# Two-layer backbone: gMLP, gated linear attention, and product-key expert layers

A Trainium2 kernel in Tile, and a series of changes to it. Each change is traced through the code, then its result is given.

Layer 0 mixes tokens with `gmlp` and layer 1 with `gla`; each is followed by an expert layer whose `Front` scores and selects experts, writes dense weights for the blocks in `DENSE` to `w_dram` through one-hot matmuls, and leaves the blocks in `GATHER` to row gathers. Most TensorE work of `gmlp` and `gla` is cut into `Unit` objects: a `run` issues matmuls or transposes into one-bank PSUM tiles (`mm`, `tr`) and returns a `post`, which `run_units` keeps in `posts` and calls later to empty those tiles on ScalarE and VectorE. Large operands are split into a high and a low float32r half. The framework orders conflicting accesses to a tile by their order in the code and inserts the semaphores; a tile's slot is free again when all accesses to the tile are done. Inside `tc.manual_schedule` the named engines keep the order in which the code issues their instructions.

## The inputs

The reference program's inputs, by name, type and shape:

~~~text
x: float32 [1, 512, 1024]
c: float32 [1, 1024]
ctx: float32 [1, 256, 1024]
c_ctx: float32 [1024]
w_mod: float32 [2, 1024, 6144]
b_mod: float32 [2, 6144]
ln_g: float32 [2, 2, 1024]
ln_b: float32 [2, 2, 1024]
a_w_in: float32 [1, 1024, 2048]
a_norm_g: float32 [1, 1024]
a_norm_b: float32 [1, 1024]
a_w_s: float32 [1, 8, 128, 128]
a_b_s: float32 [1, 8, 128]
a_w_out: float32 [1, 1024, 1024]
b_w_in: float32 [1, 1024, 3104]
b_w_gate: float32 [1, 2, 16, 512]
b_gate_bias: float32 [1, 2, 512]
b_gn_g: float32 [1, 1024]
b_w_out: float32 [1, 1024, 1024]
p_w_q: float32 [2, 1024, 1024]
p_keys: float32 [2, 2, 128, 64]
p_u: float32 [2, 16384, 1024]
p_v: float32 [2, 16384, 1024]
~~~

## The kernel

This version passes the check below. Parts that the changes do not touch are left out, as marked.

~~~python
from contextlib import ExitStack
import concourse.bass as bass
import concourse.tile as tile
from concourse import mybir
from concourse.masks import make_identity
from concourse._compat import with_exitstack
F32 = mybir.dt.float32
FR = mybir.dt.float32r
BF = mybir.dt.bfloat16
I32 = mybir.dt.int32
U32 = mybir.dt.uint32
AF = mybir.ActivationFunctionType
OP = mybir.AluOpType
AX = mybir.AxisListType
D = 1024
P = 128
KO = D // P
SEQ = 512
CTX = 256
T = SEQ + CTX
NE = 16384
NI = NE // P
ALPHA = 4.0 ** 0.25
EPS = 1e-5
NEG = -3.0e38
CAND = [16 // (a + 1) for a in range(16)]
OFF = [sum(CAND[:a]) for a in range(17)]
NCAND = OFF[16]
KINDS = "AAPAAPAA"
LAGW = 4
LATE = (5,)
SELRATE = 0.5
SB = 4
TB = 32
DENSE = {0: (0, 1, 2, 3), 1: (0, 1, 2)}
GATHER = {0: (4, 5), 1: (3,)}
@with_exitstack
def tile_backbone(ctx: ExitStack, tc: tile.TileContext, A, out, dbg=None):
    nc = tc.nc
    def pool(es, name, bufs, psum=False, side=None):
        if psum:
            return es.enter_context(tc.tile_pool(name=name, bufs=bufs, space=bass.MemoryType.PSUM, reuse_waits="tile"))
        return es.enter_context(tc.tile_pool(name=name, bufs=bufs, reuse_waits="tile", side=side))
# ... lines 44 to 47 left out
    def mm_tile():
        return ph["mm"].tile([P, 512], F32, name="mm")
    def tr_tile():
        return ph["tr"].tile([P, 512], F32, name="tr")
# ... lines 52 to 54 left out
    ident = const.tile([P, P], F32, name="ident")
    make_identity(nc, ident)
    nhalf = const.tile([P, 1], F32, name="nhalf")
    nc.vector.memset(nhalf, -0.5)
    iota = const.tile([P, P], F32, name="iota")
    nc.gpsimd.iota(iota, pattern=[[1, P]], base=0, channel_multiplier=0, allow_small_or_imprecise_dtypes=True)
    keys = const.tile([P, 2 * P], F32, name="keys")
# ... lines 62 to 70 left out
    def row_tile(p, src, tag):
        t = p.tile([P, D], F32, name=tag)
        nc.sync.dma_start(t, bcast(src))
        return t
    def split(src, hi, lo, hi_eng=None, lo_eng=None):
        hi_eng, lo_eng = hi_eng or nc.scalar, lo_eng or nc.vector
        if hi_eng is nc.scalar:
            nc.scalar.copy(hi, src)
        else:
            hi_eng.tensor_copy(hi, src)
        lo_eng.tensor_tensor(lo, src, hi.bitcast(F32), op=OP.subtract)
# ... lines 82 to 87 left out
    def load_raw(src):
        ts = []
        for h in range(2):
            t = ph["raw"].tile([P, KO // 2, 256], F32, name="raw")
# ... lines 92 to 94 left out
    class Weights:
        def __init__(self, src):
            self.src, self.raw, self.t = src, {}, {}
        def load(self, q):
            self.raw[q] = load_raw(self.src[:, q * 256:(q + 1) * 256])
        def split(self, q, lo=None):
            raw = self.raw.pop(q)
            hi = ph["whl"].tile([P, KO, 256], FR, name="whi")
            lw = ph["whl"].tile([P, KO, 256], FR, name="wlo")
            for h in range(2):
                split(raw[h], hi[:, h * 4:h * 4 + 4, :], lw[:, h * 4:h * 4 + 4, :], lo_eng=(lo or (nc.gpsimd, nc.gpsimd))[h])
            self.t[q] = (hi, lw)
        def tile(self, q):
            if q not in self.t:
                self.load(q)
                self.split(q)
            return self.t[q]
        def cols(self, k, c):
            return [t[:, k, (c % 2) * P:(c % 2 + 1) * P] for t in self.tile(c // 2)]
        def rows(self, k, q):
            return [t[:, k, :] for t in self.tile(q)]
    class Unit:
        def __init__(self, us, run, w=None, q=None, raw=None, flush=False):
            self.us, self.run, self.w, self.q, self.src = us, run, w, q, raw
            self.loaded = self.ready = False
            self.flush = flush
        def load(self):
            if self.w is not None:
                self.w.load(self.q)
            elif self.src is not None:
                self.raw = load_raw(self.src)
    def run_units(units, filler, ahead=2, bufs=2):
        posts, count = [], [0]
        def fetch(n):
# ... lines 129 to 148 left out
        while posts:
            posts = [p for p in [p() for p in posts] if p]
    def natural(ps, act, b, w, n):
        for q in range(2):
            mm3(ps[:, q * 256:(q + 1) * 256], KO, lambda k: [a[:, k, b * P:(b + 1) * P] for a in act],
                lambda k: w.rows(k, n * 2 + q))
    def natural_q(ps, act, b, w, q):
        mm3(ps, KO, lambda k: [a[:, k, b * P:(b + 1) * P] for a in act], lambda k: w.rows(k, q))
    def transposed(ps, w, c, act):
        mm3(ps, KO, lambda k: w.cols(k, c), lambda k: [a[:, k, :] for a in act])
    ones = const.tile([1, 2], F32, name="ones")
    nc.vector.memset(ones, 1.0)
    scT = const.tile([P, KO, 2], F32, name="scT")
    nc.sync.dma_start(scT, A["ccT"])
    nc.scalar.activation(scT, scT, AF.Silu)
    mcol = const.tile([P, 2, 4, KO, 2], F32, name="mcol")
    COLS = {0: 0, 1: 1, 3: 2, 4: 3}
    def mod_unit(l, j, q):
        sl = slice(j * D + q * 256, j * D + (q + 1) * 256)
        def run(u, half=None):
            if half in (None, 0):
                u.mrow = ph["mw"].tile([2, 256], F32, name="mrow")
                u.ps = mm_tile()
                brow = ph["mw"].tile([1, 256], F32, name="brow")
                nc.sync.dma_start(brow, A["b_mod"][l:l + 1, sl])
                nc.tensor.matmul(u.ps[:2, :256], ones, brow, start=True, stop=False)
            for k in range(KO) if half is None else range(half * 4, half * 4 + 4):
                nc.tensor.matmul(u.ps[:2, :256], scT[:, k, :], u.raw[k // 4][:, k % 4, :],
                                 start=False, stop=(k == KO - 1))
            return post if half in (None, 1) else None
        def post():
            nc.scalar.activation(unit.mrow, unit.ps[:2, :256], AF.Copy, bias=1.0 if j in (1, 4) else 0.0)
            if j not in (0, 1):
                nc.sync.dma_start(m_dram[l, j, :, q * 256:(q + 1) * 256], unit.mrow)
            if j not in COLS:
                return None
            pc = tr_tile()
            for k in range(2):
                nc.tensor.matmul(pc[:, k * 2:k * 2 + 2], unit.mrow[:, k * P:(k + 1) * P],
                                 ident[:2, :2], start=True, stop=True)
            def post2():
                nc.scalar.copy(mcol[:, l, COLS[j], q * 2:q * 2 + 2].rearrange("p k s -> p (k s)"), pc[:, :4])
            return post2
        unit = Unit(3.4, run, raw=A["w_mod"][l, :, sl])
        return unit
    def modulation(units):
        units = list(units)
        for n, u in enumerate(units):
            for m in units[n:n + 3]:
                if not m.loaded:
                    m.load()
                    m.loaded = True
            u.run(u, 0)
            yield 1
            p = u.run(u, 1)
            yield 1
            p = p()
            if p:
                yield 1
                p()
    def col(l, j, k, s):
        return mcol[:, l, COLS[j], k, s:s + 1]
    def ln_stats(x, n, width):
        mv = stat.tile([P, n, 2], F32, name="mv")
        sub = max(1, width // 512)
        w = width // sub
        for i in range(n):
            bs = stat.tile([P, 2, 6], F32, name="bs")
# ... lines 217 to 219 left out
        rs = stat.tile([P, n], F32, name="rs")
# ... lines 221 to 223 left out
        return mv, rs
    def layer_norm(dst, x, g, b):
        mv, rs = ln_stats(x, 1, D)
        nc.vector.scalar_tensor_tensor(dst, x, mv[:, 0, 0:1], g, op0=OP.subtract, op1=OP.mult)
        nc.vector.scalar_tensor_tensor(dst, dst, rs, b, op0=OP.mult, op1=OP.add)
    def residual_norm(dst, t, x, mix, g, lg, lb):
        for n in range(2):
            sl = slice(n * 512, (n + 1) * 512)
            nc.vector.tensor_mul(t[:, sl], mix[n], g[:, sl])
        nc.vector.scalar_tensor_tensor(t, x, ALPHA, t, op0=OP.mult, op1=OP.add)
        layer_norm(dst, t, lg, lb)
    def transpose_block(dst, src, n=KO, evac=None):
        for k4 in range(0, n, 4):
            pt = tr_tile()
# ... lines 238 to 240 left out
    ENG = mybir.EngineType
    ALL = {ENG.PE, ENG.DVE, ENG.Activation, ENG.Pool}
    PAIRS = {0: ((0, 1), (2, 3), (4, 5)), 1: ((0, 1), (2, 3))}
    def selection(l, b, sc, wk, wk2, res):
        tv = wk2.tile([P, 8, 2, 16], F32, name="tv")
        ti = wk2.tile([P, 8, 2, 16], U32, name="ti")
# ... lines 247 to 259 left out
        tib = wk.tile([P, 8, 2, 16], BF, name="tib")
        nc.vector.tensor_copy(tib.rearrange("p a b c -> p (a b c)"), ti.rearrange("p a b c -> p (a b c)"))
        cs = wk.tile([P, 8, NCAND], F32, name="cs")
# ... lines 263 to 269 left out
        ts = wk.tile([P, 8, 16], F32, name="ts")
        tp = wk.tile([P, 8, 16], U32, name="tp")
# ... lines 272 to 274 left out
        w = wk2.tile([P, 8, 16], F32, name="wts")
        nc.vector.tensor_tensor(w, ts, ts[:, :, 0:1].to_broadcast([P, 8, 16]), op=OP.subtract)
        nc.scalar.activation(w, w, AF.Exp)
        pos = wk.tile([P, P], F32, name="pos")
        nc.vector.tensor_copy(pos, tp.rearrange("p a b -> p (a b)"))
        ab = wk.tile([P, 2, P], F32, name="ab")
        tail = wk.tile([P, P], F32, name="tail")
        nc.vector.tensor_scalar(tail, pos, float(OFF[8]), 0.0, op0=OP.subtract, op1=OP.max)
        def passed(a):
            st = wk2.tile([P, P], F32, name="st")
# ... lines 285 to 296 left out
        isel = wk2.tile([P, 2, P], F32, name="isel")
        for p in range(2):
            for h4 in range(2):
                hs = slice(h4 * 4, h4 * 4 + 4)
                oh = wk2.tile([P, 4, 16, 16], BF, name="oh", bufs=1)
                oh2 = wk2.tile([P, 4, 16, 8], BF, name="oh2", bufs=1)
# ... lines 303 to 309 left out
        sm = wk2.tile([P, 8], F32, name="sm")
# ... lines 311 to 314 left out
        if b in GATHER[l]:
            idx = ph["keep"].tile([P, P], I32, name=f"idx{b}")
            wt = ph["keep"].tile([P, P], F32, name=f"wt{b}")
            f = wk.tile([P, P], F32, name="pos")
# ... lines 319 to 323 left out
    def dense_prep(b, sel, wk2):
# ... lines 325 to 329 left out
        pT = wk2.tile([P, 4, P], F32, name="pT")
# ... lines 331 to 333 left out
    def dense_weights(l, b, pT, wk2, flight, kinds):
        bi = DENSE[l].index(b)
        def group(t0, kind):
            oj = wk2.tile([P, 4, P], F32, name="oj", bufs=LAGW + 2)
            oi = wk2.tile([P, 4, P], F32, name="oi", bufs=LAGW + 2)
            i1, i2, w4, n1 = [pT[:, q, t0:t0 + 4] for q in range(4)]
            grid = iota[:, None, :].to_broadcast([P, 4, P])
            def wide(a):
                return a[:, :, None].to_broadcast([P, 4, P])
            nc.vector.tensor_tensor(oj, wide(i2), grid, op=OP.is_equal)
            nc.gpsimd.tensor_tensor(oj, oj, wide(w4), op=OP.mult)
            if kind == "V":
                nc.vector.tensor_tensor(oi, wide(i1), grid, op=OP.is_equal)
            elif kind == "P":
                for t in range(4):
                    nc.gpsimd.tensor_scalar(oi[:, t, :], iota, i1[:, t:t + 1], None, op0=OP.is_equal)
            else:
                for t in range(4):
                    nc.scalar.activation(oi[:, t, :], iota, AF.Abs, bias=n1[:, t:t + 1])
                o = oi.rearrange("p t i -> p (t i)")
                nc.scalar.activation(o, o, AF.Relu, bias=1.0, scale=-1.0)
            return oj, oi
        def finish(oj, oi, stg, t32, t4):
            ps = mm_tile()
            for t in range(4):
                nc.tensor.matmul(ps[:, t * P:(t + 1) * P], oj[:, t, :], oi[:, t, :], start=True, stop=True)
            nc.scalar.copy(stg[:, :, t4 * 4:t4 * 4 + 4], ps.rearrange("p (t i) -> p i t", t=4))
            if t4 == TB // 4 - 1:
                nc.sync.dma_start(w_dram[l][bi * (P // TB) + t32].rearrange("g p n -> p g n"),
                                  stg.rearrange("p (g i) t -> p g (i t)", g=NI // SB))
        for t32 in range(P // TB):
            stg = wk2.tile([P, NI, TB], F32, name="stg")
            for t4 in range(TB // 4):
                new = group(t32 * TB + t4 * 4, kinds[t4])
                flight.append((finish, (*new, stg, t32, t4)))
                yield
    class Front:
        def __init__(self, l, es):
            self.l, self.es = l, es
            self.blocks = DENSE[l] + GATHER[l]
            self.sc, self.sel, self.done, self.scp = {}, {}, set(), {}
            self.wk = pool(es, f"pf{l}", 1, side="right")
            self.wk2 = pool(es, f"pg{l}", 2, side="right")
# ... lines 377 to 379 left out
            self.credit, self.limit, self.spent = 0.0, 0, 0.0
        def room(self, es, blocks, side="right"):
            p = pool(es, f"sc{self.l}_{blocks[0]}", 1, side=side)
            for b in blocks:
                self.scp[b] = p
        def choose(self):
            for b in self.blocks:
                yield from selection(self.l, b, self.sc[b], self.wk, self.wk2, self.sel)
                self.done.add(b)
        def select(self, us):
            self.credit += us
            while self.credit > 0 and len(self.done) < self.limit:
                c = next(self.steps, 0.0)
                self.credit -= c
                self.spent += c
            self.credit = min(self.credit, 0.0)
        def q_units(self, pair, act):
            l, w = self.l, Weights(A["p_w_q"][self.l])
            def unit(h2i):
                def run(u):
# ... lines 400 to 402 left out
                    def post():
                        qT = self.wk2.tile([P, 2, 2 * P], F32, name="qT")
                        nc.scalar.copy(qT.rearrange("p k t -> p (k t)"), ps)
                        pss = []
                        for bi, b in enumerate(pair):
                            if h2i == 0:
                                self.sc[b] = self.scp[b].tile([P, 16, P], F32, name=f"sc{b}")
# ... lines 410 to 423 left out
        def weights(self, fill, ready):
            l, blocks = self.l, self.blocks
            with ExitStack() as e3:
# ... lines 427 to 433 left out
                def drain(n):
                    while len(flight) > n:
                        f, args = flight.pop(0)
                        f(*args)
                total = 32 * len(DENSE[l])
                rate = left / (total - 12)
                step, start = 0, None
                for n, b in enumerate(DENSE[l]):
                    while b not in self.done:
                        self.spent += next(self.steps)
                    if b not in prep:
                        prep[b] = dense_prep(b, self.sel, w2)
                    nxt = DENSE[l][n + 1] if n + 1 < len(DENSE[l]) else None
                    for t, _ in enumerate(dense_weights(l, b, prep[b], w2, flight, KINDS)):
                        step += 1
                        drain(LAGW)
                        self.select(rate)
                        if step % 3:
                            next(fill, None)
# ... lines 453 to 467 left out
    def load_u(l, i):
        up, Ur, Ui = ph["u"]
        if i < NI:
            Ur[i] = up.tile([P, KO * P], F32, name="uraw")
            nc.sync.dma_start(Ur[i], A["uT"][l, i])
    def split_u(i):
        up, Ur, Ui = ph["u"]
        if i < NI:
            uh = up.tile([P, KO * P], FR, name="uh", bufs=3)
            ul = up.tile([P, KO * P], FR, name="ul", bufs=3)
# ... lines 478 to 488 left out
    def peer_main(l, hT, after):
        nd = len(DENSE[l])
        TT = nd * P
        with ExitStack() as es:
# ... lines 493 to 500 left out
            acc = [accp.tile([P, D], F32, name=f"acc{i}") for i in range(nd)]
            utab, vtab = [A[n].rearrange("l e d -> (l e) d") for n in ("p_u", "p_v")]
            LAG = 4
            zs = {b: ph["keep"].tile([P, P], F32, name=f"z{b}") for b in GATHER[l]}
            def fetch(kind, b, e):
                if kind == 2 and e == 0:
                    gst["h2"] = accp.tile([P, D], F32, name="gh2")
                    nc.sync.dma_start(gst["h2"], x1_dram[l, b])
                g = gath.tile([P, D], F32, name="g")
# ... lines 510 to 518 left out
            def consume(kind, b, e, g):
# ... lines 520 to 531 left out
                if e == 0:
                    gst["acc"] = accp.tile([P, D], F32, name="gacc")
# ... lines 534 to 552 left out
            def load_wt(s):
                if s < NI // SB:
                    wt[s] = gp.tile([P, TT // TB, SB, TB], F32, name="wt")
                    nc.sync.dma_start(wt[s].rearrange("p g i t -> p g (i t)"),
                                      w_dram[l][:, s].rearrange("g p n -> p g n"))
            def load_v(i):
                if i < NI:
                    Vr[i] = gp.tile([P, D], F32, name="vraw")
                    nc.sync.dma_start(Vr[i], A["p_v"][l, i * P:(i + 1) * P])
            def split_v(i):
                if i < NI:
                    vh = vp.tile([P, D], FR, name="vh")
                    vl = vp.tile([P, D], FR, name="vl")
                    split(Vr[i], vh, vl, lo_eng=nc.vector)
                    Vi[i] = (vh, vl)
            def z_unit(i):
                ps = pz.tile([P, 512], F32, name="z")
# ... lines 570 to 572 left out
                g = gp.tile([P, TT], F32, name="gz")
                nc.scalar.activation(g, ps[:, :TT], AF.Gelu_apprx_tanh)
                def post():
                    gv = g.rearrange("p (a t) -> p a t", t=TB)
                    nc.vector.tensor_mul(gv, gv, wt[i // SB][:, :, i % SB, :])
                    ah = ap.tile([P, TT], FR, name="ah")
                    al = ap.tile([P, TT], FR, name="al")
                    split(g, ah, al)
                    Ai[i] = (ah, al)
                return post
            def v_unit(s, tt):
                ts_ = slice(tt * P, (tt + 1) * P)
                po = [pv.tile([P, 512], F32, name="v") for _ in range(2)]
# ... lines 586 to 591 left out
                def post():
                    for n in range(2):
                        d = acc[tt][:, n * 512:(n + 1) * 512]
                        if s == 0:
                            nc.vector.tensor_copy(d, po[n])
                        else:
                            nc.vector.tensor_add(d, d, po[n])
# ... lines 599 to 638 left out
    def peer_end(l, blocks, emit):
        with ExitStack() as es:
# ... lines 641 to 645 left out
            for b in blocks:
                x1 = wk.tile([P, D], F32, name="x1")
                f = wk.tile([P, D], F32, name="f")
                t = wk.tile([P, D], F32, name="t")
# ... lines 650 to 652 left out
                emit(b, x1)
    def block_done(l, b, x1, wk2, dst):
        nc.sync.dma_start(x1_dram[l, b], x1)
        to_hT(l, 4, 3, stream(b), x1, dst, wk2)
    def to_hT(l, js, jb, s, x, dst, wk2):
        hi, lo = dst
        def evac(k4, pt):
            f = wk2.tile([P, 4, P], F32, name="hf", bufs=1)
# ... lines 661 to 665 left out
    def h_tiles(which):
        n = SEQ if which == "l" else CTX
        p = hpool if which == "l" else ph["hc"]
        return [p.tile([P, KO, n], FR, name=f"h{which}{q}") for q in "hl"]
    def block_of(ht, b):
        o = (b if b < 4 else b - 4) * P
        return [t[:, :, o:o + P] for t in ht]
    def gmlp(ef, eq, front):
        h = {"l": h_tiles("l"), "c": h_tiles("c")}
        def act(pair, ht):
            o = 0 if pair[0] >= 4 else pair[0] * P
            return [t[:, :, o:o + 2 * P] for t in ht["c" if pair[0] >= 4 else "l"]]
# ... lines 678 to 683 left out
        wsT = we.tile([P, 8, P], F32, name="wsT")
        nc.sync.dma_start(wsT, A["wsT"])
        bias = we.tile([P, 8, P], F32, name="bias")
        ngb = we.tile([P, 2, KO], F32, name="ngb")
        nc.sync.dma_start(ngb, A["norm_gb"])
        ones_sq = we.tile([P, P], F32, name="ones_sq")
# ... lines 690 to 700 left out
        def x_part(pair, k4):
# ... lines 702 to 704 left out
            f = wk2.tile([P, D], F32, name="v").rearrange("p (k t) -> p k t", k=4)
            nc.sync.dma_start(f, src[k4 * P:(k4 + 4) * P, t0:t0 + 2 * P].rearrange("(k p) t -> p k t", p=P))
            def post():
                for k in range(4):
                    nc.scalar.activation(f[:, k, :], f[:, k, :], AF.Identity,
                                         scale=col(0, 1, k4 + k, s), bias=col(0, 0, k4 + k, s))
                split(f, hi[:, k4:k4 + 4, :], lo[:, k4:k4 + 4, :], hi_eng=nc.vector)
# ... lines 712 to 717 left out
                    def post():
                        r = p()
                        return chain(r) if r else m
# ... lines 721 to 724 left out
        U = {}
        def u_part(pair, k4):
            if pair[0] == 0:
                return U[0][:, k4:k4 + 4, :]
            o = (pair[0] - 2) * P
            return U[1 + k4 // 4][:, :, o:o + 2 * P]
        def u_unit(g, w, q):
            def run(u):
                if g == 0:
                    if q == 0:
                        U[0] = we.tile([P, 4, 4 * P], F32, name="u", bufs=2).rearrange("p a (b t) -> p (a b) t", b=2)
# ... lines 736 to 740 left out
                if q % 2 == 0:
                    U[1 + q // 2] = we.tile([P, 4, 4 * P], F32, name="u", bufs=2)
                pss = []
                for c in range(2):
                    ps = mm_tile()
                    for i, pair in enumerate(((2, 3), (4, 5))):
                        transposed(ps[:, i * 256:(i + 1) * 256], w, q * 2 + c, act(pair, h))
                    pss.append(ps)
                def post():
                    for c in range(2):
                        nc.scalar.activation(U[1 + q // 2][:, (q % 2) * 2 + c, :], pss[c], AF.Gelu_apprx_tanh)
                return post
            return Unit(5.2 if g == 0 else 10.4, run, w, q)
        V, X = {}, {}
        def v_unit(pair, w, q):
            def run(u):
                if q == 0:
                    for b in pair:
                        V[b] = wk2.tile([P, D], F32, name="v")
                ps = mm_tile()
                a = act(pair, h)
                for i in range(2):
                    natural_q(ps[:, i * 256:(i + 1) * 256], a, i, w, q)
                def post():
                    for i, b in enumerate(pair):
                        nc.scalar.activation(V[b][:, q * 256:(q + 1) * 256], ps[:, i * 256:(i + 1) * 256],
                                             AF.Gelu_apprx_tanh)
                    if q == 3:
                        for b in pair:
                            mv, rs = ln_stats(V[b], 1, D)
                            nc.vector.tensor_scalar(V[b], V[b], mv[:, 0, 0:1], rs, op0=OP.subtract, op1=OP.mult)
                return post
            return Unit(5.2, run, w, q)
        def s_unit(pair, i):
            b = pair[i]
            def run(u):
                pss = []
                for h4 in range(2):
                    ps = mm_tile()
                    for hh in range(4):
                        c = h4 * 4 + hh
                        nc.tensor.matmul(ps[:, hh * P:(hh + 1) * P], V[b][:, c * P:(c + 1) * P], wsT[:, c, :],
                                         start=True, stop=True)
                    pss.append(ps)
                def post():
                    for h4 in range(2):
                        sb = wk2.tile([P, 4, P], F32, name="hf")
                        for hh in range(4):
                            c = h4 * 4 + hh
                            nc.vector.scalar_tensor_tensor(sb[:, hh, :], pss[h4][:, hh * P:(hh + 1) * P],
                                                           ngb[:, 0, c:c + 1], bias[:, c, :], op0=OP.mult, op1=OP.add)
                        ut = u_part(pair, h4 * 4)[:, :, i * P:(i + 1) * P]
                        nc.vector.tensor_mul(ut, ut, sb)
                        split(ut, *[t[:, h4 * 4:h4 * 4 + 4, i * P:(i + 1) * P] for t in act(pair, h)])
                return post
            return Unit(1.8, run)
        rows = {}
        def w_unit(pair, w, q):
            def run(u):
                if q == 0:
                    for b in pair:
                        X[b] = wk2.tile([P, D], F32, name="x1")
                        nc.sync.dma_start(X[b], A["x"][b * P:(b + 1) * P] if b < 4 else A["ctx"][(b - 4) * P:(b - 3) * P])
                    if pair[0] in (0, 4):
                        rows["g1"] = row_tile(wk, m_dram[0, 2, stream(pair[0])], "g1")
                    if pair[0] == 0:
                        rows["lg"] = row_tile(wk, A["ln_g"][0, 0], "lg")
                        rows["lb"] = row_tile(wk, A["ln_b"][0, 0], "lb")
                ps = mm_tile()
                for i in range(2):
                    mm3(ps[:, i * 256:(i + 1) * 256], KO,
                        lambda k: [t[:, k, i * P:(i + 1) * P] for t in act(pair, h)],
                        lambda k: w.rows(k, q))
                sl = slice(q * 256, (q + 1) * 256)
                def post():
                    t = wk2.tile([P, 4, P], F32, name="hf").rearrange("p (i a) b -> p i (a b)", i=2)
                    nc.vector.tensor_tensor(t, ps.rearrange("p (i n) -> p i n", i=2),
                                            rows["g1"][:, None, sl].to_broadcast([P, 2, 256]), op=OP.mult)
                    for i, b in enumerate(pair):
                        nc.vector.scalar_tensor_tensor(X[b][:, sl], X[b][:, sl], ALPHA, t[:, i, :], op0=OP.mult, op1=OP.add)
                    if q == 3:
                        for b in pair:
                            layer_norm(X[b], X[b], rows["lg"], rows["lb"])
                            dump("x1_0" if b < 4 else "c1", b if b < 4 else b - 4, X[b])
                            nc.sync.dma_start(x1_dram[0, b], X[b])
                return post
            return Unit(5.2, run, w, q)
        def t_unit(pair, i):
            b = pair[i]
            def run(u):
                pts = []
                for k4 in range(0, KO, 4):
                    pt = tr_tile()
                    for k in range(4):
                        nc.tensor.transpose(pt[:, k * P:(k + 1) * P], X[b][:, (k4 + k) * P:(k4 + k + 1) * P], ident)
                    pts.append(pt)
                def post():
                    hi, lo = [t[:, :, i * P:(i + 1) * P] for t in act(pair, h2)]
                    for n, pt in enumerate(pts):
                        f = wk2.tile([P, 4, P], F32, name="hf")
                        for k in range(4):
                            c = n * 4 + k
                            nc.scalar.activation(f[:, k, :], pt[:, k * P:(k + 1) * P], AF.Identity,
                                                 scale=col(0, 4, c, stream(b)), bias=col(0, 3, c, stream(b)))
                        split(f, hi[:, n * 4:n * 4 + 4, :], lo[:, n * 4:n * 4 + 4, :], hi_eng=nc.vector)
                return post
            return Unit(1.8, run)
        def do(f):
            return Unit(0.1, lambda u: f())
        WU, WV, WO = [lambda n=n, sl=sl: Weights(A[n][:, sl]) for n, sl in
                      (("a_w_in", slice(0, D)), ("a_w_in", slice(D, 2 * D)), ("a_w_out", slice(0, D)))]
        M = {(j, q): mod_unit(0, j, q) for j in range(6) for q in range(4)}
        P0, P1, P2 = (0, 1), (2, 3), (4, 5)
        def vs(pair):
            w = WV()
            return [v_unit(pair, w, q) for q in range(4)]
# ... lines 857 to 905 left out
    def gla():
        SCALE = 128.0 ** -0.5
        W = A["b_w_in"]
# ... lines 909 to 916 left out
        mk = wk.tile([P, 4, P], F32, name="mk")
        tri = wk.tile([P, 4, P], F32, name="tri")
# ... lines 919 to 926 left out
        qT = wk.tile([P, 4, SEQ], F32, name="qT")
        kL = wk.tile([P, 4, SEQ], F32, name="kL")
        wg = wk.tile([33, 2, 512], F32, name="wg")
        glT = wk.tile([33, T], F32, name="glT")
        S = [wk.tile([P, 4, 256], F32, name=f"S{d}") for d in range(2)]
# ... lines 932 to 943 left out
        kC = w1.tile([P, 4, CTX], F32, name="kC")
        kT = [kL[:, :, b * P:(b + 1) * P] for b in range(4)] + [kC[:, :, b * P:(b + 1) * P] for b in range(2)]
        v = {b: (wk if b < 4 else w1).tile([P, D], F32, name=f"v{b}") for b in range(6)}
        X, ORDER = {}, (4, 5, 0, 1, 2, 3)
        def load_x(n):
            if n < 6:
                X[ORDER[n]] = w2.tile([P, D], F32, name="x")
                nc.sync.dma_start(X[ORDER[n]], x2_dram[ORDER[n]])
        def transposed_input(x, dst, j, jb, s, f_pool):
# ... lines 953 to 958 left out
            def post():
                hi, lo = dst
                for n, pt in enumerate(pts):
                    f = f_pool.tile([P, 4, P], F32, name="hf")
                    for k in range(4):
                        c = n * 4 + k
                        nc.scalar.activation(f[:, k, :], pt[:, k * P:(k + 1) * P], AF.Identity,
                                             scale=col(1, j, c, s), bias=col(1, jb, c, s))
                    split(f, hi[:, n * 4:n * 4 + 4, :], lo[:, n * 4:n * 4 + 4, :], hi_eng=nc.vector)
# ... lines 968 to 970 left out
            def run(u):
                p = transposed_input(X[b], block_of(h["l" if b < 4 else "c"], b), 1, 0, stream(b), w2)
                def post():
                    p()
                    load_x(n + 2)
                return post
            return Unit(1.8, run)
        def k_unit(w, q):
            def run(u):
                lat, cps = [], mm_tile() if q >= 2 else None
                for c in range(2):
                    ps = mm_tile()
                    transposed(ps, w, q * 2 + c, h["l"])
                    lat.append(ps)
                    if q >= 2:
                        transposed(cps[:, c * 256:(c + 1) * 256], w, q * 2 + c, h["c"])
                def post():
                    for c in range(2):
                        cc = q * 2 + c
                        if q < 2:
                            nc.scalar.activation(qT[:, cc, :], lat[c], AF.Copy, scale=SCALE)
                        else:
                            nc.vector.tensor_copy(kL[:, cc - 4, :], lat[c])
                    if q >= 2:
                        nc.scalar.copy(kC[:, q * 2 - 4:q * 2 - 2, :].rearrange("p c t -> p (c t)"), cps)
                return post
            return Unit(10.4 if q < 2 else 15.6, run, w, q, flush=True)
        wgl = w1.tile([P, KO, 32], F32, name="wgl")
        wgh = [w1.tile([P, KO, 32], FR, name=f"wgate{n}") for n in "hl"]
        def gl_load():
            nc.sync.dma_start(wgl, W[:, 3072:3104].rearrange("(k p) n -> p k n", p=P))
            split(wgl, *wgh)
        def gl_unit():
            def run(u):
                pss = [mm_tile(), mm_tile()]
                for ps, key, n in zip(pss, "lc", (SEQ, CTX)):
                    mm3(ps[:32, :n], KO, lambda k: (wgh[0][:, k, :], wgh[1][:, k, :]), lambda k: [a[:, k, :] for a in h[key]])
                def post():
                    nc.scalar.copy(glT[:32, 0:SEQ], pss[0][:32, :])
                    nc.scalar.copy(glT[:32, SEQ:T], pss[1][:32, :CTX])
                return post
            return Unit(8.0, run, flush=True)
        def v_unit(w, q):
            def run(u):
                pss = [mm_tile() for _ in range(3)]
                for b in range(6):
                    natural_q(pss[b // 2][:, b % 2 * 256:b % 2 * 256 + 256], h["l" if b < 4 else "c"],
                              b if b < 4 else b - 4, w, q)
                def post():
                    for b in range(6):
                        src = pss[b // 2][:, b % 2 * 256:b % 2 * 256 + 256]
                        dst = v[b][:, q * 256:(q + 1) * 256]
                        if b % 2:
                            nc.vector.tensor_copy(dst, src)
                        else:
                            nc.scalar.copy(dst, src)
                return post
            return Unit(15.6, run, w, q, flush=True)
        gn = row_tile(w1, A["b_gn_g"], "gn")
        def r_unit(w, q):
            sl = slice(q * 256, (q + 1) * 256)
            def run(u):
                pss = [mm_tile() for _ in range(2)]
                for b in range(4):
                    natural_q(pss[b // 2][:, b % 2 * 256:b % 2 * 256 + 256], h["l"], b, w, q)
                def post():
                    for n, ps in enumerate(pss):
                        rt = w2.tile([P, 2, 256], F32, name="rt")
                        nc.scalar.activation(rt.rearrange("p b n -> p (b n)"), ps, AF.Silu)
                        nc.vector.tensor_tensor(rt, rt, gn[:, None, sl].to_broadcast([P, 2, 256]), op=OP.mult)
                        nc.sync.dma_start(r_dram[n * 2:n * 2 + 2, :, sl].rearrange("b p n -> p b n"), rt)
                return post
            return Unit(10.4, run, w, q, flush=True)
        ITEMS = [(4, 0), (5, 1), (5, 0), (4, 1), (3, 1), (2, 1), (1, 1), (0, 1), (0, 0), (1, 0), (2, 0), (3, 0)]
        G, I = {}, {}
        def gates(n):
            if n >= len(ITEMS):
                return
            b, d = ITEMS[n]
            ps = mm_tile()
            nc.tensor.matmul(ps, glT[:, b * P:(b + 1) * P], wg[:, d, :], start=True, stop=True)
            t = it.tile([P, 512], F32, name="t", bufs=1)
            G[n] = it.tile([P, 512], F32, name="gl")
# ... lines 1054 to 1057 left out
        def decays(n):
# ... lines 1059 to 1068 left out
            def post():
                x = I[n] = {}
                dec = x["dec"] = it.tile([P, 4, 2], F32, name="dec")
                e = x["e"] = it.tile([P, 512], F32, name="e")
                ends = bT.rearrange("p (h c t) -> p h c t", h=4, c=2)[:, :, :, 63 if d == 0 else 0]
                if b < 4:
                    qi = x["qi"] = it.tile([P, 4, P], F32, name="qi")
                    ki = x["ki"] = it.tile([P, 4, P], F32, name="ki", bufs=1)
                    nc.scalar.activation(qi.rearrange("p h t -> p (h t)"), bT, AF.Exp)
                    nc.scalar.activation(ki.rearrange("p h t -> p (h t)"), bT, AF.Exp, scale=-1.0)
                nc.scalar.activation(dec, ends, AF.Exp)
                nc.scalar.activation(e, ps, AF.Exp)
                if b < 4:
                    nc.vector.tensor_mul(qi, qi, qT[:, :, b * P:(b + 1) * P])
                    nc.vector.tensor_mul(ki, ki, kT[b])
                nc.vector.tensor_mul(e, e, pk)
            return post
        def attention(n):
# ... lines 1087 to 1093 left out
            def post():
                a = x["a"] = it.tile([P, 4, P], F32, name="att", bufs=1)
                nc.vector.memset(a, 0.0)
                nc.vector.copy_predicated(a, mk[:, d, None, :].bitcast(U32).to_broadcast([P, 4, P]),
                                          ps.rearrange("p (h t) -> p h t", h=4))
            return post
        O = {}
        def outputs(n):
# ... lines 1102 to 1117 left out
            def update(c, pss):
                for k in range(4):
                    nc.vector.scalar_tensor_tensor(St[:, k, :], St[:, k, :], x["dec"][:, k, c:c + 1],
                                                   pss[k // 2][:, k % 2 * 256:k % 2 * 256 + 256], op0=OP.mult, op1=OP.add)
            def inter(c, po):
                rs = slice(c * 64, (c + 1) * 64)
                for k in range(4):
                    dst, vs = po[k // 2][rs, k % 2 * 256:k % 2 * 256 + 256], slice(k * 256, (k + 1) * 256)
                    nc.tensor.matmul(dst, x["a"][:, k, rs], v[b][:, vs], start=True, stop=False)
                    nc.tensor.matmul(dst, x["qi"][:, k, rs], St[:, k, :], start=False, stop=True)
            p1 = kv(first)
            if b >= 4:
                update(first, p1)
                p2 = kv(second)
                update(second, p2)
                return
            po = [mm_tile(), mm_tile()]
            inter(first, po)
            update(first, p1)
            if not last:
                p2 = kv(second)
            inter(second, po)
            if not last:
                update(second, p2)
            o = fin.tile([P, D], F32, name="o")
# ... lines 1143 to 1152 left out
        def next_bwd(b):
            if b < 4:
                O["b"] = f1.tile([P, D], F32, name="ob")
                nc.sync.dma_start(O["b"], o_dram[b])
                O["r", b] = f1.tile([P, D], F32, name="rt")
# ... lines 1158 to 1164 left out
        def step(n):
            b, d = ITEMS[n]
            def run(u):
                if n == 8:
                    next_bwd(0)
                p3 = attention(n)
                p2 = decays(n + 1)
                p3()
                p2()
                outputs(n)
                gates(n + 2)
                if d == 0 and b < 4:
                    readout(b)
                    next_bwd(b + 1)
            return Unit(12.1 if b < 4 else 6.8, run, flush=True)
        OH = {}
        def to_unit(b):
            def run(u):
                pts = []
                for k4 in range(0, KO, 4):
                    pt = tr_tile()
                    for k in range(4):
                        nc.tensor.transpose(pt[:, k * P:(k + 1) * P], O[b][:, (k4 + k) * P:(k4 + k + 1) * P], ident)
                    pts.append(pt)
                def post():
                    oh, ol = block_of(hl, b)
                    OH[b] = (oh, ol)
                    for n, pt in enumerate(pts):
                        sl = slice(n * 4, n * 4 + 4)
                        p3 = pt.rearrange("p (k t) -> p k t", k=4)
                        nc.scalar.copy(oh[:, sl, :], p3)
                        nc.vector.tensor_tensor(ol[:, sl, :], p3, oh[:, sl, :].bitcast(F32), op=OP.subtract)
                return post
            return Unit(1.8, run)
        def w_unit(pair, w, q):
            sl = slice(q * 256, (q + 1) * 256)
            def run(u):
                if q == 0:
                    for b in pair:
                        X[b] = fin.tile([P, D], F32, name="x1", bufs=4)
                        nc.sync.dma_start(X[b], x2_dram[b])
                ps = mm_tile()
                for i, b in enumerate(pair):
                    mm3(ps[:, i * 256:(i + 1) * 256], KO, lambda k: [t[:, k, :] for t in OH[b]], lambda k: w.rows(k, q))
                def post():
                    t = fin.tile([P, 2, 256], F32, name="tw", bufs=1)
                    nc.vector.tensor_tensor(t, ps.rearrange("p (i n) -> p i n", i=2),
                                            rows["g1"][:, None, sl].to_broadcast([P, 2, 256]), op=OP.mult)
                    for i, b in enumerate(pair):
                        nc.vector.scalar_tensor_tensor(X[b][:, sl], X[b][:, sl], ALPHA, t[:, i, :], op0=OP.mult, op1=OP.add)
                    if q == 3:
                        for b in pair:
                            layer_norm(X[b], X[b], rows["lg"], rows["lb"])
                            dump("x1_1", b, X[b])
                            nc.sync.dma_start(x1_dram[1, b], X[b])
                return post
            return Unit(5.2, run, w, q)
        def t_unit(b):
            return Unit(1.8, lambda u: transposed_input(X[b], block_of(hl, b), 4, 3, 0, fin))
        def do(f):
            return Unit(0.1, lambda u: f())
        wqk, wv, wr = [Weights(W[:, n * D:(n + 1) * D]) for n in range(3)]
        K, V, R = [[f(w, q) for q in range(4)] for f, w in ((k_unit, wqk), (v_unit, wv), (r_unit, wr))]
# ... lines 1228 to 1230 left out
        with tc.manual_schedule(engines=ALL):
            run_units([t1_unit(n) for n in range(6)] + [K[2], K[3], gl_unit()] + V
                      + [do(lambda: gates(0)), R[0], do(lambda: (gates(1), decays(0)())[:0]), R[1], step(0), R[2], step(1),
                         K[0], step(2), K[1], R[3], step(3)], lambda us: None)
            ep.close()
            ef = ExitStack()
            fin = pool(ef, "fin1", 2)
            f1 = pool(ef, "fin2", 1)
            ph["mw"] = pool(ef, "mw1", 2)
            M = {j: [mod_unit(1, j, q) for q in range(4)] for j in LATE}
            rows = {n: row_tile(f1, src, n) for n, src in (("lg", A["ln_g"][1, 0]), ("lb", A["ln_b"][1, 0]),
                                                           ("g1", m_dram[1, 2, 0]))}
            units = [step(n) for n in range(4, 11)] + [to_unit(0), to_unit(1), step(11)]
            wa, wb = [[w_unit(p, w, q) for q in range(4)] for p, w in
                      (((0, 1), Weights(A["b_w_out"])), ((2, 3), Weights(A["b_w_out"])))]
            units += wa[:2] + [to_unit(2), to_unit(3)] + wa[2:] + wb[:2] + [t_unit(0), t_unit(1)] + wb[2:] + M[LATE[-1]] + [t_unit(2), t_unit(3)]
            run_units(units, lambda us: None)
            ef.close()
        return {"l": hl}, es
    def layer(l):
        with ExitStack() as es:
# ... lines 1252 to 1254 left out
            with ExitStack() as ef:
# ... lines 1256 to 1272 left out
                if l == 1:
                    front = Front(l, ef)
                    front.room(ef, front.blocks)
                    with tc.manual_schedule(engines={ENG.PE}):
                        run_units([u for p in PAIRS[1] for u in front.q_units(p, pair_of(h2)(p))], lambda us: None)
                eq.close()
                man = es.enter_context(ExitStack())
                man.enter_context(tc.manual_schedule(engines={ENG.Pool, ENG.DVE}))
                front.weights(modulation([mod_unit(1, j, q) for j in (1, 0, 2, 3, 4, 5) if j not in LATE for q in range(4)][2:])
                              if l == 0 else iter(()), lambda: peer_start(l, eu))
            def emit(b, x):
                if l == 0:
# ... lines 1285 to 1327 left out
def kernel(**inputs):
# ... lines 1329 to 1335 left out
    for name, a in layout(inputs).items():
        arrays[f"in_{name}_dram"] = a
        aps[name] = nc.dram_tensor(f"in_{name}_dram", a.shape, _mybir.dt.from_np(a.dtype), kind="ExternalInput").ap()
    o = nc.dram_tensor("out_0_dram", (SEQ, D), _mybir.dt.float32, kind="ExternalOutput").ap()
# ... lines 1340 to 1344 left out
~~~

## The check

Each version is built for the chip and then run in the instruction-level simulator with its race detector on. The run must end, and the outputs must be finite and agree with the reference within bounds. A version can fail by a data race (a PSUM bank conflict among them), a semaphore race, a deadlock, NaN or inf, wrong values, a read of memory that it has not written, or a refusal by the build. The simulator fills memory that was never written with NaN and refuses most reads of bytes that still belong to an earlier tile. Tile gives a tile its slot at its first write; tiles of one tag take their slots in the order in which the code first writes them, while other ready work may be reordered; a deadlock over slots is found when the kernel is built.

## Change 1, to the kernel above

~~~diff
--- before.py
+++ after.py
@@ -1236,14 +1236,12 @@
             ef = ExitStack()
             fin = pool(ef, "fin1", 2)
             f1 = pool(ef, "fin2", 1)
-            ph["mw"] = pool(ef, "mw1", 2)
-            M = {j: [mod_unit(1, j, q) for q in range(4)] for j in LATE}
             rows = {n: row_tile(f1, src, n) for n, src in (("lg", A["ln_g"][1, 0]), ("lb", A["ln_b"][1, 0]),
                                                            ("g1", m_dram[1, 2, 0]))}
             units = [step(n) for n in range(4, 11)] + [to_unit(0), to_unit(1), step(11)]
             wa, wb = [[w_unit(p, w, q) for q in range(4)] for p, w in
                       (((0, 1), Weights(A["b_w_out"])), ((2, 3), Weights(A["b_w_out"])))]
-            units += wa[:2] + [to_unit(2), to_unit(3)] + wa[2:] + wb[:2] + [t_unit(0), t_unit(1)] + wb[2:] + M[LATE[-1]] + [t_unit(2), t_unit(3)]
+            units += wa[:2] + [to_unit(2), to_unit(3)] + wa[2:] + wb[:2] + [t_unit(0), t_unit(1)] + wb[2:] + [t_unit(2), t_unit(3)]
             run_units(units, lambda us: None)
             ef.close()
         return {"l": hl}, es
@@ -1278,7 +1276,7 @@
                 eq.close()
                 man = es.enter_context(ExitStack())
                 man.enter_context(tc.manual_schedule(engines={ENG.Pool, ENG.DVE}))
-                front.weights(modulation([mod_unit(1, j, q) for j in (1, 0, 2, 3, 4, 5) if j not in LATE for q in range(4)][2:])
+                front.weights(modulation([mod_unit(1, j, q) for j in (1, 0, 2, 3, 4, 5) for q in range(4)][2:])
                               if l == 0 else iter(()), lambda: peer_start(l, eu))
             def emit(b, x):
                 if l == 0:
~~~

The layer 1 modulation units with j = 5 move from gla's last unit list into the modulation filler of front.weights, and pool mw1 goes. Two things are to be checked: whether the filler is run to its end, so that m_dram[1, 5] is complete before it is read, and whether ph["mw"] and ph["raw"] name open pools whenever a moved unit runs.

`DENSE[0]` has four blocks and `dense_weights` yields 4 x 8 = 32 times for each, so `step` runs to 128 and `if step % 3:` lets 86 calls of `next(fill, None)` through. `modulation` yields three times for the 14 units with j in `COLS` and twice for the 8 with j = 2 or 5, 58 in all. Call 59 ends it, with `m_dram[1, 5]` stored. The moved units share the generator, `ph["mw"]` and `ph["raw"]` of the 18 already there.

What decides is gla's list. Where four `M` units stood, `t_unit(2)` now follows `wb[3]` directly. A `run` returns its `post` into `posts`, and the closing `while posts:` serves posts still owed after the last `run`; `t_unit` has no `flush=True`. So the transposes that fill `pts` are issued before `wb[3]`'s post, which updates columns 768:1024 of `X[2]` and calls `layer_norm`.

Dependencies follow code order. The transposes read `X[2]` unnormalised, with columns 768:1024 still the row from `x2_dram`. Block 2 enters the expert layer finite but wrong.

Verdict: it gives wrong values.

Result: the version gave wrong values.

~~~text
output 0 (1, 512, 1024): relative error 3.032e-01 (under 2e-2 is asked for); farthest at (0, 373, 928): 5.623322486877441 for -1.3870669603347778
~~~

## Change 2, to the kernel above

~~~diff
--- before.py
+++ after.py
@@ -1040,7 +1040,7 @@
                         nc.vector.tensor_tensor(rt, rt, gn[:, None, sl].to_broadcast([P, 2, 256]), op=OP.mult)
                         nc.sync.dma_start(r_dram[n * 2:n * 2 + 2, :, sl].rearrange("b p n -> p b n"), rt)
                 return post
-            return Unit(10.4, run, w, q, flush=True)
+            return Unit(10.4, run, w, q)
         ITEMS = [(4, 0), (5, 1), (5, 0), (4, 1), (3, 1), (2, 1), (1, 1), (0, 1), (0, 0), (1, 0), (2, 0), (3, 0)]
         G, I = {}, {}
         def gates(n):
@@ -1122,9 +1122,8 @@
             def inter(c, po):
                 rs = slice(c * 64, (c + 1) * 64)
                 for k in range(4):
-                    dst, vs = po[k // 2][rs, k % 2 * 256:k % 2 * 256 + 256], slice(k * 256, (k + 1) * 256)
-                    nc.tensor.matmul(dst, x["a"][:, k, rs], v[b][:, vs], start=True, stop=False)
-                    nc.tensor.matmul(dst, x["qi"][:, k, rs], St[:, k, :], start=False, stop=True)
+                    nc.tensor.matmul(po[k // 2][rs, k % 2 * 256:k % 2 * 256 + 256], x["qi"][:, k, rs], St[:, k, :],
+                                     start=False, stop=True)
             p1 = kv(first)
             if b >= 4:
                 update(first, p1)
~~~

r_unit is built without flush=True, and inter keeps only the matmul of x["qi"] with St, issued with start=False. Two things are to be checked: whether r_unit's posts still release their PSUM tiles and fill r_dram before those are needed, and whether every column of po holds the product of x["a"] and v[b], with its written-bits set, when inter accumulates there.

`r_unit`'s `post` is unchanged: `nc.scalar.activation` reads each `ps`, and `rt` goes to `r_dram`. All four R units stand in the first `run_units` call, whose closing `while posts:` calls every post still owed, while `next_bwd(0)` is first called by `step(8)` in the second call. The flag alters when a post comes, not what it reads or stores.

`po = [mm_tile(), mm_tile()]` is followed directly by `inter(first, po)`. The matmul of `x["a"]` with `v[b]`, which carried `start=True`, is gone, so the first write into each `po` tile is `x["qi"]` times `St` with `start=False`.

The Trainium skill's page "PSUM — Partial Sum Buffer" says that such a matmul adds where the written-bit is set, and that the bits belong to the physical bank. `step(4)`, the first with b < 4, comes after many `mm` tiles; tiles filled in two halves leave at least columns 256:512 set. `inter` therefore adds onto bytes of an earlier `mm` tile, a read that is refused. The product with `x["a"]` is lost too, but the accumulation stops the simulator first.

Verdict: it reads memory that it has not written, or goes out of bounds.

Result: the version read memory that it had not written, or went out of bounds.

~~~text
RuntimeError: Attempt to read data for psum tensor mm_21915 (id: 778) accessed memory that's potentially conflicting with
  - mm_21832 (line 49, id: 771)
~~~

## Change 3, to the kernel above

~~~diff
--- before.py
+++ after.py
@@ -1176,7 +1176,9 @@
                 if d == 0 and b < 4:
                     readout(b)
                     next_bwd(b + 1)
-            return Unit(12.1 if b < 4 else 6.8, run, flush=True)
+            u = Unit(12.1 if b < 4 else 6.8, run)
+            u.flush = True
+            return u
         OH = {}
         def to_unit(b):
             def run(u):
@@ -1187,7 +1189,11 @@
                         nc.tensor.transpose(pt[:, k * P:(k + 1) * P], O[b][:, (k4 + k) * P:(k4 + k + 1) * P], ident)
                     pts.append(pt)
                 def post():
-                    oh, ol = block_of(hl, b)
+                    if b < 2:
+                        oh, ol = [t[:, :, (2 + b) * P:(3 + b) * P] for t in hl]
+                    else:
+                        oh, ol = [wk.tile([P, D], F32, name=f"v{(b - 2) * 2 + i}").bitcast(FR).rearrange(
+                            "p (k t) -> p k t", k=KO) for i in range(2)]
                     OH[b] = (oh, ol)
                     for n, pt in enumerate(pts):
                         sl = slice(n * 4, n * 4 + 4)
@@ -1201,7 +1207,7 @@
             def run(u):
                 if q == 0:
                     for b in pair:
-                        X[b] = fin.tile([P, D], F32, name="x1", bufs=4)
+                        X[b] = fin.tile([P, D], F32, name="x1")
                         nc.sync.dma_start(X[b], x2_dram[b])
                 ps = mm_tile()
                 for i, b in enumerate(pair):
~~~

step sets flush after construction, to_unit writes its halves to other hl columns or to new v0–v3 tiles, and x1 takes the pool's default slot count. Two things are to be checked: whether the x1 tiles of pair (2, 3) can get slots without a cyclic wait on t_unit's reads, and whether all reads of the old hl columns and v tiles precede to_unit's writes.

`fin` is `pool(ef, "fin1", 2)`: `X[0]` and `X[1]` take both `x1` slots in `wa[0]`, and the DMAs into `X[2]` and `X[3]` in `wb[0]` wait for the stores to `x1_dram` and the transposes of `t_unit(0)` and `t_unit(1)`. Ahead of those on TensorE stand `wb[0]` and `wb[1]`, whose matmuls read `OH` and weights, never `X`. VectorE stalls at `X[2]` in `wb[0]`'s post, yet the `layer_norm` that the transposes need is earlier, in `wa[3]`'s post. `nc.scalar.activation` empties `t_unit(0)`'s two `pt` tiles into two `hf` slots without VectorE. SP is not in `ALL`, so other loads pass. No circle closes.

`h["l"]` is read by the K, V, R and gate units, all in the first `run_units` call; `to_unit(0)` and `to_unit(1)` write blocks 2 and 3 in the second. `t_unit(0)` and `t_unit(1)` write blocks 0 and 1. `v0` to `v3` are last read by `step(8)` to `step(11)`, before `to_unit(2)` takes `v0`, `v1` and `to_unit(3)` takes `v2`, `v3`, each 8 x 128 floats. `u.flush = True` sets the attribute that `__init__` sets.

Verdict: it passes the check.

Result: the version passed the check.

## Change 4, to the kernel above

~~~diff
--- before.py
+++ after.py
@@ -26,7 +26,7 @@
 CAND = [16 // (a + 1) for a in range(16)]
 OFF = [sum(CAND[:a]) for a in range(17)]
 NCAND = OFF[16]
-KINDS = "AAPAAPAA"
+KINDS = {"A": (0.6, 1.7, 1.0), "P": (0.6, 0.0, 3.3), "V": (1.2, 0.0, 1.0), "C": (0.0, 1.7, 3.5)}
 LAGW = 4
 LATE = (5,)
 SELRATE = 0.5
@@ -340,8 +340,12 @@
             grid = iota[:, None, :].to_broadcast([P, 4, P])
             def wide(a):
                 return a[:, :, None].to_broadcast([P, 4, P])
-            nc.vector.tensor_tensor(oj, wide(i2), grid, op=OP.is_equal)
-            nc.gpsimd.tensor_tensor(oj, oj, wide(w4), op=OP.mult)
+            if kind == "C":
+                for t in range(4):
+                    nc.gpsimd.tensor_scalar(oj[:, t, :], iota, i2[:, t:t + 1], w4[:, t:t + 1], op0=OP.is_equal, op1=OP.mult)
+            else:
+                nc.vector.tensor_tensor(oj, wide(i2), grid, op=OP.is_equal)
+                nc.gpsimd.tensor_tensor(oj, oj, wide(w4), op=OP.mult)
             if kind == "V":
                 nc.vector.tensor_tensor(oi, wide(i1), grid, op=OP.is_equal)
             elif kind == "P":
@@ -364,7 +368,7 @@
         for t32 in range(P // TB):
             stg = wk2.tile([P, NI, TB], F32, name="stg")
             for t4 in range(TB // 4):
-                new = group(t32 * TB + t4 * 4, kinds[t4])
+                new = group(t32 * TB + t4 * 4, kinds())
                 flight.append((finish, (*new, stg, t32, t4)))
                 yield
     class Front:
@@ -386,6 +390,8 @@
             for b in self.blocks:
                 yield from selection(self.l, b, self.sc[b], self.wk, self.wk2, self.sel)
                 self.done.add(b)
+        def steps_left(self):
+            return len(self.done) < len(self.blocks)
         def select(self, us):
             self.credit += us
             while self.credit > 0 and len(self.done) < self.limit:
@@ -435,6 +441,14 @@
                     while len(flight) > n:
                         f, args = flight.pop(0)
                         f(*args)
+                load = [0.0, 0.0, 0.0]
+                def kind():
+                    load[0] += rate if self.steps_left() else 0.0
+                    load[1] += 0.5
+                    k = min(KINDS, key=lambda k: (max(a + c for a, c in zip(load, KINDS[k])), sum(KINDS[k])))
+                    for e in range(3):
+                        load[e] = max(load[e], max(load) - 8.0) + KINDS[k][e]
+                    return k
                 total = 32 * len(DENSE[l])
                 rate = left / (total - 12)
                 step, start = 0, None
@@ -444,7 +458,7 @@
                     if b not in prep:
                         prep[b] = dense_prep(b, self.sel, w2)
                     nxt = DENSE[l][n + 1] if n + 1 < len(DENSE[l]) else None
-                    for t, _ in enumerate(dense_weights(l, b, prep[b], w2, flight, KINDS)):
+                    for t, _ in enumerate(dense_weights(l, b, prep[b], w2, flight, kind)):
                         step += 1
                         drain(LAGW)
                         self.select(rate)
~~~

A load model, kind(), now picks each group's kind from a cost table, and kind "C" builds oj with gpsimd.tensor_scalar alone. Two things are to be checked: whether the "C" path gives the same weighted one-hot oj as the two-instruction path, and whether any sequence of kinds lets Pool and DVE, in their fixed order, proceed without a cyclic wait.

For "C", four `nc.gpsimd.tensor_scalar` calls each write one slice `oj[:, t, :]` as `iota` equal to `i2[:, t:t + 1]`, times `w4[:, t:t + 1]`. The other path compares `wide(i2)` with `grid` and multiplies by `wide(w4)` over the same 4 x 128 elements. Both give the weight at the matching index and 0 elsewhere, and both scalars are F32 slices of `pT`. "C" is neither "V" nor "P", so `oi` comes from the Abs and Relu branch that "A" uses. `kind()` takes a minimum over the four keys, and `rate` is bound before its first call.

`oj` and `oi` have `LAGW + 2` = 6 slots. `drain(LAGW)` leaves four groups in flight after each step, so when group i is written, `finish` has been issued for group i-5 and all older ones. Group i takes the slot of group i-6, whose matmuls read only `oj` and `oi` of group i-6, written earlier in code order by Pool, VectorE or ScalarE, whatever its kind. A multiply waits for the `is_equal` just before it. Every wait on these tiles points to earlier code, so no sequence of kinds closes a circle.

Verdict: it passes the check.

Result: the version passed the check.

## Change 5, on top of change 4

~~~diff
--- before.py
+++ after.py
@@ -363,7 +363,7 @@
                 nc.tensor.matmul(ps[:, t * P:(t + 1) * P], oj[:, t, :], oi[:, t, :], start=True, stop=True)
             nc.scalar.copy(stg[:, :, t4 * 4:t4 * 4 + 4], ps.rearrange("p (t i) -> p i t", t=4))
             if t4 == TB // 4 - 1:
-                nc.sync.dma_start(w_dram[l][bi * (P // TB) + t32].rearrange("g p n -> p g n"),
+                nc.scalar.dma_start(w_dram[l][bi * (P // TB) + t32].rearrange("g p n -> p g n"),
                                   stg.rearrange("p (g i) t -> p g (i t)", g=NI // SB))
         for t32 in range(P // TB):
             stg = wk2.tile([P, NI, TB], F32, name="stg")
~~~

The store of stg to w_dram is issued from the scalar queue in place of the sync queue. Two things are to be checked: whether load_wt's sync-queue reads of w_dram wait for the completion of these stores, and whether a slot of stg is rewritten by nc.scalar.copy only after the store that reads it has finished.

Each store fills one `w_dram[l][bi * (P // TB) + t32]`, and `load_wt(s)` reads `w_dram[l][:, s]` across all of them, `TT // TB` = 16 for layer 0. The framework records the write and the later read and makes the reading DMA wait for the store's completion semaphore. The Trainium skill's page "DMA: Bandwidth & Descriptors" says that sharing a queue does not order two DMAs and that the full completion increment does, so the sync queue gave no order that the scalar queue takes away. Both are hardware queues. The store is a plain copy of 128 x 32 runs of 128 floats, 256 runs on each of 16 engines, far under the 65,535 limit.

A `stg` tile has eight `nc.scalar.copy` writers, t4 = 0 to 7, and one reader, the store. Its slot is free only when the store has completed, so the copy that begins the next tile in that slot waits for it. On the ACT queue the eight copies come first, then the store, then that copy. For its data the store waits only for copies ahead of it, so over `stg` the queue never waits for something behind itself.

Verdict: it passes the check.

Result: the version passed the check.

## Change 6, on top of change 3

~~~diff
--- before.py
+++ after.py
@@ -28,7 +28,6 @@
 NCAND = OFF[16]
 KINDS = "AAPAAPAA"
 LAGW = 4
-LATE = (5,)
 SELRATE = 0.5
 SB = 4
 TB = 32
@@ -751,7 +750,7 @@
                         nc.scalar.activation(U[1 + q // 2][:, (q % 2) * 2 + c, :], pss[c], AF.Gelu_apprx_tanh)
                 return post
             return Unit(5.2 if g == 0 else 10.4, run, w, q)
-        V, X = {}, {}
+        V, X, UH = {}, {}, {}
         def v_unit(pair, w, q):
             def run(u):
                 if q == 0:
@@ -783,6 +782,8 @@
                                          start=True, stop=True)
                     pss.append(ps)
                 def post():
+                    if i == 0:
+                        UH[pair] = we.tile([P, KO, 2 * P], FR, name="uh")
                     for h4 in range(2):
                         sb = wk2.tile([P, 4, P], F32, name="hf")
                         for hh in range(4):
@@ -790,8 +791,10 @@
                             nc.vector.scalar_tensor_tensor(sb[:, hh, :], pss[h4][:, hh * P:(hh + 1) * P],
                                                            ngb[:, 0, c:c + 1], bias[:, c, :], op0=OP.mult, op1=OP.add)
                         ut = u_part(pair, h4 * 4)[:, :, i * P:(i + 1) * P]
+                        hi = UH[pair][:, h4 * 4:h4 * 4 + 4, i * P:(i + 1) * P]
                         nc.vector.tensor_mul(ut, ut, sb)
-                        split(ut, *[t[:, h4 * 4:h4 * 4 + 4, i * P:(i + 1) * P] for t in act(pair, h)])
+                        nc.scalar.copy(hi, ut)
+                        nc.vector.tensor_tensor(ut.bitcast(FR), ut, hi.bitcast(F32), op=OP.subtract)
                 return post
             return Unit(1.8, run)
         rows = {}
@@ -809,7 +812,8 @@
                 ps = mm_tile()
                 for i in range(2):
                     mm3(ps[:, i * 256:(i + 1) * 256], KO,
-                        lambda k: [t[:, k, i * P:(i + 1) * P] for t in act(pair, h)],
+                        lambda k: (UH[pair][:, k, i * P:(i + 1) * P],
+                                   u_part(pair, k // 4 * 4)[:, k % 4, i * P:(i + 1) * P].bitcast(FR)),
                         lambda k: w.rows(k, q))
                 sl = slice(q * 256, (q + 1) * 256)
                 def post():
@@ -996,7 +1000,7 @@
                 return post
             return Unit(10.4 if q < 2 else 15.6, run, w, q, flush=True)
         wgl = w1.tile([P, KO, 32], F32, name="wgl")
-        wgh = [w1.tile([P, KO, 32], FR, name=f"wgate{n}") for n in "hl"]
+        wgh = [w1.tile([P, KO, 32], FR, name=f"wg{n}") for n in "hl"]
         def gl_load():
             nc.sync.dma_start(wgl, W[:, 3072:3104].rearrange("(k p) n -> p k n", p=P))
             split(wgl, *wgh)
@@ -1122,9 +1126,8 @@
             def inter(c, po):
                 rs = slice(c * 64, (c + 1) * 64)
                 for k in range(4):
-                    dst, vs = po[k // 2][rs, k % 2 * 256:k % 2 * 256 + 256], slice(k * 256, (k + 1) * 256)
-                    nc.tensor.matmul(dst, x["a"][:, k, rs], v[b][:, vs], start=True, stop=False)
-                    nc.tensor.matmul(dst, x["qi"][:, k, rs], St[:, k, :], start=False, stop=True)
+                    nc.tensor.matmul(po[k // 2][rs, k % 2 * 256:k % 2 * 256 + 256], x["qi"][:, k, rs], St[:, k, :],
+                                     start=False, stop=True)
             p1 = kv(first)
             if b >= 4:
                 update(first, p1)
@@ -1132,6 +1135,9 @@
                 update(second, p2)
                 return
             po = [mm_tile(), mm_tile()]
+            for k in range(4):
+                nc.tensor.matmul(po[k // 2][:, k % 2 * 256:k % 2 * 256 + 256], x["a"][:, k, :], v[b][:, k * 256:(k + 1) * 256],
+                                 start=True, stop=False)
             inter(first, po)
             update(first, p1)
             if not last:
@@ -1176,9 +1182,7 @@
                 if d == 0 and b < 4:
                     readout(b)
                     next_bwd(b + 1)
-            u = Unit(12.1 if b < 4 else 6.8, run)
-            u.flush = True
-            return u
+            return Unit(12.1 if b < 4 else 6.8, run, flush=True)
         OH = {}
         def to_unit(b):
             def run(u):
@@ -1242,14 +1246,12 @@
             ef = ExitStack()
             fin = pool(ef, "fin1", 2)
             f1 = pool(ef, "fin2", 1)
-            ph["mw"] = pool(ef, "mw1", 2)
-            M = {j: [mod_unit(1, j, q) for q in range(4)] for j in LATE}
             rows = {n: row_tile(f1, src, n) for n, src in (("lg", A["ln_g"][1, 0]), ("lb", A["ln_b"][1, 0]),
                                                            ("g1", m_dram[1, 2, 0]))}
             units = [step(n) for n in range(4, 11)] + [to_unit(0), to_unit(1), step(11)]
             wa, wb = [[w_unit(p, w, q) for q in range(4)] for p, w in
                       (((0, 1), Weights(A["b_w_out"])), ((2, 3), Weights(A["b_w_out"])))]
-            units += wa[:2] + [to_unit(2), to_unit(3)] + wa[2:] + wb[:2] + [t_unit(0), t_unit(1)] + wb[2:] + M[LATE[-1]] + [t_unit(2), t_unit(3)]
+            units += wa[:2] + [to_unit(2), to_unit(3)] + wa[2:] + wb[:2] + [t_unit(0), t_unit(1)] + wb[2:] + [t_unit(2), t_unit(3)]
             run_units(units, lambda us: None)
             ef.close()
         return {"l": hl}, es
@@ -1284,7 +1286,7 @@
                 eq.close()
                 man = es.enter_context(ExitStack())
                 man.enter_context(tc.manual_schedule(engines={ENG.Pool, ENG.DVE}))
-                front.weights(modulation([mod_unit(1, j, q) for j in (1, 0, 2, 3, 4, 5) if j not in LATE for q in range(4)][2:])
+                front.weights(modulation([mod_unit(1, j, q) for j in (1, 0, 2, 3, 4, 5) for q in range(4)][2:])
                               if l == 0 else iter(()), lambda: peer_start(l, eu))
             def emit(b, x):
                 if l == 0:
~~~

w_unit reads split products from UH and u, outputs issues the x["a"] matmuls for all k before inter, wgh's tiles are renamed, and late modulation moves to front.weights. Two things are to be checked: whether each column range of po keeps its written-bits until inter accumulates there, and whether wgl and both wgh tiles can hold w1 slots together during gl_load's split.

In `outputs`, k = 0 writes `po[0][:, 0:256]` and k = 1 writes `po[0][:, 256:512]`, both with `start=True, stop=False`. `po[0]` is 512 floats, one bank. By the Trainium skill's page "PSUM — Partial Sum Buffer", a first-flag matmul clears the bits of the whole bank on the quadrants it writes, so k = 1 clears those of k = 0 and `inter` would overwrite there; k = 2 and 3 repeat it in `po[1]`. This is a fault, but `po` is first reached at `step(4)`, in the second `run_units` call.

`gl_load` comes earlier. `f"wg{n}"` over "hl" gives the names `wgh` and `wgl`, and the raw tile is `name="wgl"` in `w1` too: one tag. The line that opens `w1` is left out, but its other printed tiles each have a name of their own, as suits a pool with one slot per tag, like `f1`. With one slot, the DMA into the raw tile takes it.

`split` then issues `lo_eng.tensor_tensor(lo, src, hi.bitcast(F32), op=OP.subtract)` on VectorE. `lo` is the second `wgl` tile and needs the slot. The slot is released after the raw tile's last reader, which is this same instruction through `src`. It waits for itself, and the matmuls of `gl_unit`, which read that tile in the first `run_units` call, stop TensorE's fixed order before any `po`.

Verdict: it deadlocks.

Result: the version deadlocked.

~~~text
DeadlockException: Deadlock detected!
Tile wgl_20020 (needed by I-20029, InstTensorTensor from kernel.py::80) is waiting for a slot of tag 'wgl' (without tag= or offset=, a tile's tag is its name) of pool 'w1' (bufs=1); all of that tag's slots are held by wgl_20018.
Tile raw_20953 (needed by I-20954, InstDMACopy from kernel.py::91) is waiting for a slot of tag 'raw' (without tag= or offset=, a tile's tag is its name) of pool 'raw1' (bufs=4); all of that tag's slots are held by raw_20627, raw_20629, raw_20790, raw_20792.
If the tiles on a line above must be live at the same time, raise bufs= for their tag or give some of them another tag.
  line 1348, in kernel: with _tile.TileContext(nc) as tc:
~~~

## Change 7, to the kernel above

~~~diff
--- before.py
+++ after.py
@@ -751,7 +751,7 @@
                         nc.scalar.activation(U[1 + q // 2][:, (q % 2) * 2 + c, :], pss[c], AF.Gelu_apprx_tanh)
                 return post
             return Unit(5.2 if g == 0 else 10.4, run, w, q)
-        V, X = {}, {}
+        V, X, UH = {}, {}, {}
         def v_unit(pair, w, q):
             def run(u):
                 if q == 0:
@@ -783,6 +783,8 @@
                                          start=True, stop=True)
                     pss.append(ps)
                 def post():
+                    if i == 0:
+                        UH[pair] = we.tile([P, KO, 2 * P], FR, name="uh")
                     for h4 in range(2):
                         sb = wk2.tile([P, 4, P], F32, name="hf")
                         for hh in range(4):
@@ -790,8 +792,10 @@
                             nc.vector.scalar_tensor_tensor(sb[:, hh, :], pss[h4][:, hh * P:(hh + 1) * P],
                                                            ngb[:, 0, c:c + 1], bias[:, c, :], op0=OP.mult, op1=OP.add)
                         ut = u_part(pair, h4 * 4)[:, :, i * P:(i + 1) * P]
+                        hi = UH[pair][:, h4 * 4:h4 * 4 + 4, i * P:(i + 1) * P]
                         nc.vector.tensor_mul(ut, ut, sb)
-                        split(ut, *[t[:, h4 * 4:h4 * 4 + 4, i * P:(i + 1) * P] for t in act(pair, h)])
+                        nc.scalar.copy(hi, ut)
+                        nc.vector.tensor_tensor(ut.bitcast(FR), ut, hi.bitcast(F32), op=OP.subtract)
                 return post
             return Unit(1.8, run)
         rows = {}
~~~

s_unit's post writes the high half of the gated product to a new UH tile and the low half in place over u, no longer into h. Two things are to be checked: whether the operands w_unit takes from act(pair, h) hold the gated product, and whether each pair's uh tile can get its slot in we when s_unit first writes it.

`s_unit`'s post now puts the high half into `UH[pair]` with `nc.scalar.copy` and the low half over u through `ut.bitcast(FR)`. `w_unit` is untouched: it still reads `[t[:, k, i * P:(i + 1) * P] for t in act(pair, h)]`. The removed `split(ut, ...)` was the line that wrote the gated product into `act(pair, h)`. Those tiles therefore keep the split input that `u_unit` and `v_unit` multiplied to form u and v, and `a_w_out` is applied to that input.

A pair's `uh` tile, 8 x 256 four-byte elements per partition, is first written by the scalar copy in the post with i == 0. Its only readers are the subtractions in that pair's two `s_unit` posts, through `hi.bitcast(F32)`. No matmul reads it, so its slot comes free with the pair's second post.

Every operand of `w_unit` has been written, so nothing is refused and nothing is NaN. The sum with `ALPHA` times x and `layer_norm` stay finite, but `X` and all that follows come from the wrong operand.

Verdict: it gives wrong values.

Result: the version gave wrong values.

~~~text
output 0 (1, 512, 1024): relative error 1.390e+00 (under 2e-2 is asked for); farthest at (0, 264, 136): 6.113315105438232 for -9.854679107666016
~~~
